# A change to a kernel

A Trainium2 kernel in Tile. Each change is traced through the code before it is run; then its result is given, and at the end why.

## The inputs

From the reference program:

~~~python
D_MODEL = 1024
BATCH = 1
SEQ = 512
DEPTH = 1
D_MIX = D_MODEL
D_PLE = 256
DA = D_MIX // 2
HA = 4
DA_V = DA // HA
DA_QK = DA_V // 2
DB = D_MIX - DA
HB = 16
DB_H = DB // HB
D_IN = 3 * DA + 3 * DB
GRID_W = 64
WIN_R = 8
WIN_C = 16
Q_COLS = 16
K_COLS = 32
ROPE_THETA = 10000.0
EPS = 1e-6
Q_BLOCK = 128
NEG = -1e30
N_GROUPS = 4
EXPERTS_PER_GROUP = 8
N_EXPERTS = N_GROUPS * EXPERTS_PER_GROUP
TOP_K = 2
D_EXPERT = 512
MOE_BLOCK = 128
DEPTH_2 = 2
CTX_LEN = 256
NORM_EPS = 1e-6
N_MIXERS = 2
GQA_HEADS = 16
GQA_KV_HEADS = 4
GQA_GROUP = GQA_HEADS // GQA_KV_HEADS
GQA_HEAD_DIM = 64
GQA_WIDTH = GQA_HEADS * GQA_HEAD_DIM
GQA_KV_WIDTH = GQA_KV_HEADS * GQA_HEAD_DIM
GQA_IN_COLS = 2 * GQA_KV_WIDTH + 2 * GQA_WIDTH
GQA_CTX_COLS = 2 * GQA_KV_WIDTH
MLA_HEADS = 16
MLA_NOPE = 64
MLA_ROPE = 32
MLA_V = 64
MLA_Q_LORA = 384
MLA_KV_LORA = 256
MLA_WIDTH = MLA_HEADS * MLA_V
MLA_CTX_COLS = MLA_KV_LORA + MLA_ROPE
MLA_IN_COLS = MLA_CTX_COLS + MLA_Q_LORA + MLA_WIDTH
def setup_inputs(seed=0):
    out = dict(first_inputs(seed))
    for name, value in second_inputs(seed + 1).items():
        if name != "x":
            out[name + "_2"] = value
    return out
def setup_inputs(seed=0):
    import zlib
    import numpy as np
    out = dict(_drawn_inputs(seed))
    spreads = {}
    factors = {'g_qa': 3.269,
     'g_ka': 3.58,
     'lam_k2': 8.0,
     'g_qb': 8.0,
     'g_kb': 8.0,
     'rpb': 2.919,
     'g_plg': 8.0,
     'g_ple': 6.802,
     'ctx_2': 7.205,
     'c_ctx_2': 2.834,
     'l0_b_mod_2': 8.0,
     'l0_norm_2': 8.0,
     'l0_q_norm_2': 8.0,
     'l0_k_norm_2': 8.0,
     'l1_b_mod_2': 8.0,
     'l1_norm_2': 8.0,
     'l1_kv_a_norm_2': 8.0,
     'l1_q_a_norm_2': 8.0,
     'l1_w_q_b_2': 4.831,
     'l1_q_norm_2': 8.0,
     'l1_k_nope_norm_2': 8.0,
     'l1_k_rope_norm_2': 8.0}
    for name, (base, spread) in spreads.items():
        noise = np.random.default_rng([zlib.crc32(name.encode()), seed]).standard_normal(out[name].shape)
        drawn = base * np.exp(spread * noise) if base else spread * noise
        out[name] = __import__('jax').numpy.asarray(drawn.astype(out[name].dtype))
    for name, factor in factors.items():
        out[name] = (out[name] * factor).astype(out[name].dtype)
    return out
~~~

## The kernel

This version passes the check below. Parts that the changes do not touch are left out, as marked.

~~~python
import math
from contextlib import ExitStack
from itertools import chain
import concourse.bass as bass
import concourse.tile as tile
from concourse import mybir
from concourse.bass import ds
from concourse.masks import make_identity
from concourse._compat import with_exitstack
F32 = mybir.dt.float32
F32R = mybir.dt.float32r
BF16 = mybir.dt.bfloat16
# ... lines 13 to 15 left out
OP = mybir.AluOpType
# ... lines 17 to 19 left out
P = 128
S = 512
NC4 = S // P
D = 1024
# ... lines 24 to 28 left out
EPS = 1e-6
# ... lines 30 to 48 left out
    def hik(self, k):
        return self.t[k // self.per][:, 0, k % self.per]
    def lok(self, k):
        return self.t[k // self.per][:, 1, k % self.per]
    def hi(self, k, c):
        return self.hik(k)[:, c * P:(c + 1) * P]
    def lo(self, k, c):
        return self.lok(k)[:, c * P:(c + 1) * P]
@with_exitstack
def block_kernel(ctx: ExitStack, tc: tile.TileContext, I, out, dbg=None):
    nc = tc.nc
    dbg = dbg or (lambda name, ap: None)
    cst = ctx.enter_context(tc.tile_pool(name="cst", bufs=1))
    pool = {t: ctx.enter_context(tc.tile_pool(name=t, bufs=n)) for t, n in
            (("px", N_X), ("praw", N_RAW), ("pw", N_W), ("py", N_Y), ("pk", N_K), ("p2", N_2))}
    sm = ctx.enter_context(tc.tile_pool(name="sm", bufs=2))
    dr = ctx.enter_context(tc.tile_pool(name="dr", bufs=1, space=DRAM))
    psS = ctx.enter_context(tc.tile_pool(name="psS", bufs=2, space=PSUM))
    psT = ctx.enter_context(tc.tile_pool(name="psT", bufs=2, space=PSUM))
    psD = ctx.enter_context(tc.tile_pool(name="psD", bufs=2, space=PSUM))
    def allocator(p):
        def f(shape, dt=F32, name=p):
            return pool[p].tile(shape, dt, name=name, tag=p)
        return f
    XT, RAW, W, Y, K3, T2 = (allocator(p) for p in pool)
    def SM(shape, tag, dt=F32, bufs=2):
        return sm.tile(shape, dt, name=tag, tag=tag, bufs=bufs)
    def S2():
        return psS.tile([P, 2, 512], F32, name="s2", tag="s2")
    def T1(dt=F32):
        return psT.tile([P, 512], dt, name="t1", tag="t1")
    def D1(dt=F32):
        return psD.tile([P, 512], dt, name="d1", tag="d1")
    def TP(dt=F32):
        return (D1 if beside[0] else T1)(dt)
    beside = [False]
    def ap_of(src, offset, dims):
        return bass.AP(tensor=src.tensor, offset=src.offset + offset, ap=dims)
    def row_bc(src, n, offset=0):
        return ap_of(src, offset, [[0, P], [1, n]])
    def load(dst, src):
        nc.sync.dma_start(dst, src)
    store = load
    def load_row(t, src, n, offset=0):
        load(t[0:1], ap_of(src, offset, [[n, 1], [1, n]]))
        def spread():
            for o in range(0, n, 512):
                m = min(512, n - o)
                ps = T1()[:, :m]
                mm(ps, ones_row, t[0:1, o:o + m], True, True)
                copy(t[:, o:o + m], ps)
        return spread
    def rows(c):
        return slice(c * P, (c + 1) * P)
    def mm(o, l, r, start, stop):
        nc.tensor.matmul(o, l, r, start=start, stop=stop)
    def tr(o, x):
        nc.tensor.transpose(o, x, identr if x.dtype == F32R else ident)
    eng = {"act": nc.scalar, "dve": nc.vector, "pool": nc.gpsimd}
    held = dict.fromkeys(eng, 0.0)
    def busy(**us):
        for e, t in us.items():
            held[e] += t
        top = max(held.values()) - 4.0
        for e in held:
            held[e] = max(held[e], top)
    def share(**us):
        e = min(us, key=lambda e: held[e] + us[e])
        busy(**{e: us[e]})
        return eng[e]
    def kcols(ap):
        return math.prod(ap.shape[1:]) / 1000
    def copy(o, i, on=("act", "dve")):
        us = dict(act=0.06 + 0.83 * kcols(o), dve=0.07 + 1.04 * kcols(o))
        e = share(**{n: us[n] for n in on})
        (e.copy if e is nc.scalar else e.tensor_copy)(o, i)
    def sub_lo(lo, x, hi):
        nc.vector.tensor_tensor(lo, x, hi.bitcast(F32), op=OP.subtract)
    def split2(hi, lo, x):
        e = share(act=0.1 + 0.83 * kcols(hi), dve=0.07 + 0.8 * kcols(hi))
        (e.copy if e is nc.scalar else e.tensor_copy)(hi, x)
        e = share(dve=0.07 + 1.04 * kcols(hi), pool=0.1 + 2.3 * kcols(hi))
        e.tensor_tensor(lo, x, hi.bitcast(F32), op=OP.subtract)
    def rsq(ssq, n, inv_n, pool=True):
        m, y, u = (SM([P, n], t, bufs=3) for t in ("rs_m", "rs_y", "rs_u"))
        nc.vector.tensor_scalar(m, ssq, inv_n, EPS, op0=OP.mult, op1=OP.add)
        if pool and n <= 4:
            nc.gpsimd.tensor_tensor(y, m, mhalf.to_broadcast([P, n]), op=OP.pow)
            return y
        nc.vector.tensor_scalar(y.bitcast(I32), m.bitcast(I32), 1, None, op0=OP.logical_shift_right)
        nc.vector.tensor_scalar(y.bitcast(I32), y.bitcast(I32), -1, 0x5F3759DF, op0=OP.mult, op1=OP.add)
        for _ in range(3):
            nc.vector.scalar_tensor_tensor(u, m, -0.5, y, op0=OP.mult, op1=OP.mult)
            nc.vector.tensor_mul(u, u, y)
            nc.vector.scalar_tensor_tensor(y, u, 1.5, y, op0=OP.add, op1=OP.mult)
        return y
    class Dense:
        def __init__(self, view, nk, ranges, X=None, ntc=NC4, evac=None, ps=None, place=()):
            self.view, self.nk, self.ranges, self.X, self.ntc, self.evac = view, nk, ranges, X, ntc, evac
            self.place, self.fine, self.solo = list(place), 0, None
            self.ncol = sum(n for _, n in ranges)
            self.raw, self.sp, self.ps = [], [], ps or D1
        def load(self, n=None):
            while 2 * len(self.raw) < self.nk and n != 0:
                k0 = 2 * len(self.raw)
                kn = min(2, self.nk - k0)
                t = RAW([P, kn, self.ncol], name="raw")
                o = 0
                for c0, m in self.ranges:
                    load(t[:, :, o:o + m], self.view[:, k0:k0 + kn, c0:c0 + m])
                    o += m
                self.raw.append(t)
                n = n and n - 1
            return self
        def split(self, n=None):
            while len(self.sp) < len(self.raw) and n != 0:
                src = self.raw[len(self.sp)]
                kn = src.shape[1]
                lo_flip[0] += 1
                e = nc.vector if lo_flip[0] % lo_mod[0] == 0 else nc.gpsimd
                if self.solo:
                    hi = [self.solo([P, self.ncol], F32R, name="whi") for _ in range(kn)]
                    for k, t in enumerate(hi):
                        nc.scalar.copy(t, src[:, k])
                else:
                    t = (self.place.pop(0) if self.place else W)(list(src.shape), F32R, name="whi")
                    nc.scalar.copy(t, src)
                    whole = t
                    hi = [t[:, k] for k in range(kn)]
                if self.solo or len(self.sp) < self.fine:
                    lo = [(self.solo or K3)([P, self.ncol], F32R, name="wlo") for _ in range(kn)]
                    for k, t in enumerate(lo):
                        e.tensor_tensor(t, src[:, k], hi[k].bitcast(F32), op=OP.subtract)
                else:
                    t = (self.place.pop(0) if self.place else W)(list(src.shape), F32R, name="wlo")
                    e.tensor_tensor(t, src, whole.bitcast(F32), op=OP.subtract)
                    lo = [t[:, k] for k in range(kn)]
                self.sp.append((hi, lo))
                n = n and n - 1
            return self
        def chunk(self, c):
            o = self.ps()[:, :self.ncol]
            X, nk = self.X, self.nk
            for k in range(nk):
                hi, lo = self.sp[k // 2][0][k % 2], self.sp[k // 2][1][k % 2]
                mm(o, X.hi(k, c), hi, k == 0, False)
                mm(o, X.hi(k, c), lo, False, False)
                mm(o, X.lo(k, c), hi, False, k == nk - 1)
            self.evac(c, o)
    lo_flip, lo_mod = [0], [1]
    def run_blocks(ds_, done=None, nxt=()):
        for _ in blocks(ds_, done, nxt):
            pass
    def blocks(ds_, done=None, nxt=()):
        q = list(ds_) + list(nxt)
        q[0].load().split()
        for i, d in enumerate(ds_):
            n = q[i + 1] if i + 1 < len(q) else None
            for c in range(d.ntc):
                if n is not None and c == max(0, d.ntc - 2):
                    n.load().split()
                d.chunk(c)
                yield
            if done:
                done(i)
                yield
# ... lines 215 to 228 left out
        late = []
        pos = [0, 0]
        def advance(lag):
            if len(late) - pos[0] > lag:
                late[pos[0]][0]()
                pos[0] += 1
            if pos[0] - pos[1] > 1:
                late[pos[1]][1]()
                pos[1] += 1
        cur = make[0]()
        for f in cur[0]:
            f()
        for i in range(len(make)):
            _, n, st, end, lag = cur
            nxt = make[i + 1]() if i + 1 < len(make) else None
            prep = ahead(nxt[0]) if nxt else []
            per = -(-len(prep) // max(1, n - 1))
            for c in range(n):
                if lag > 1:
                    advance(lag - 1)
                st[0](c)
                def values(st=st, c=c, end=end if c == n - 1 else None):
                    st[2](c)
                    if end:
                        end()
                late.append((lambda st=st, c=c: st[1](c), values))
                if lag == 1:
                    advance(lag)
                for f in prep[:per]:
                    f()
                prep = prep[per:]
                yield
            cur = nxt
        while pos[1] < len(late):
            if pos[0] < len(late):
                late[pos[0]][0]()
                pos[0] += 1
            if pos[0] - pos[1] > 1 or pos[0] == len(late):
                late[pos[1]][1]()
                pos[1] += 1
    def prepared(make, others, first):
        for _ in range(first):
            next(others, None)
        prep, *rest = make()
        for f in ahead(prep):
            f()
            next(others, None)
        return lambda: ([], *rest)
    def ahead(prep):
        runs = []
        for f in prep:
            if f.__name__ == "stage":
                runs.append([[f], []])
            else:
                runs[-1][1].append(f)
        out = []
        for i in range(len(runs) + PREP_LEAD):
            if i < len(runs):
                out += runs[i][0]
            if i >= PREP_LEAD:
                out += runs[i - PREP_LEAD][1]
        return out
    def make_X(y, nk, dst=None):
        hi, lo = dst or (XT([P, nk, P], F32R, name=s) for s in ("Xhi", "Xlo"))
        for k0 in range(0, nk, 4):
            kn = min(4, nk - k0)
            ps = T1()
            for k in range(kn):
                tr(ps[:, k * P:(k + 1) * P], y[:, k0 + k::nk])
            pv = ps[:, :kn * P].rearrange("p (k t) -> p k t", k=kn)
            nc.scalar.copy(hi[:, k0:k0 + kn], pv)
            sub_lo(lo[:, k0:k0 + kn], pv, hi[:, k0:k0 + kn])
        return hi, lo
    def make_Xs(ys, nk, place=Y):
        per = 1024 // (nk * P)
        X = []
        for c, y in enumerate(ys):
            if c % per == 0:
                t = [place([P, min(per, len(ys) - c), nk, P], F32R, name=s) for s in ("Xhi", "Xlo")]
            X.append(make_X(y, nk, [u[:, c % per] for u in t]))
# ... lines 309 to 316 stand in the diff
        return g[:, None, :].to_broadcast([P, nh, g.shape[-1]])
    def rope(y, A, Bt, q):
        nh, d = y.shape[1], y.shape[2]
        t = T2([P, nh, d], name="rope_t")
        Bb = bcast_h(Bt, nh)
        for a in range(0, d, 2 * q):
            nc.gpsimd.tensor_tensor(t[:, :, a:a + q], y[:, :, a + q:a + 2 * q], Bb[:, :, a:a + q], op=OP.mult)
            nc.gpsimd.tensor_tensor(t[:, :, a + q:a + 2 * q], y[:, :, a:a + q], Bb[:, :, a + q:a + 2 * q], op=OP.mult)
        nc.vector.tensor_tensor(y, y, bcast_h(A, nh), op=OP.mult)
        nc.vector.tensor_tensor(y, y, t, op=OP.add)
    def head_norm(dst, nh, d, view, finish, other=None, tag="pssq", gain=None):
        st = {}
        def evac(c, ps):
            if c == 0:
                st["ssq"] = SM([P, NC4, nh], tag + str(nh), bufs=2)
            st["n"] = c + 1
            pv, y = view(ps), dst(c)
            nc.scalar.copy(y, pv)
            if other:
                other(c, ps)
            sq = T2([P, nh, d], name="sq")
            nc.scalar.activation(sq, y, AF.Square)
            nc.vector.tensor_reduce(st["ssq"][:, c], sq, op=OP.add, axis=AX.X)
        def done():
            n = st["n"]
            r = rsq(st["ssq"][:, :n].rearrange("p c h -> p (c h)"), n * nh, 1.0 / d)
            r = r.rearrange("p (c h) -> p c h", c=n)
            for c in range(n):
                y = dst(c)
                o = 0
                if gain is not None:
                    o = gain.shape[-1]
                    for h in range(nh):
                        scaled(y[:, h, :o], y[:, h, :o], r[:, c, h:h + 1], gain)
                if o < d:
                    nc.vector.tensor_tensor(y[:, :, o:], y[:, :, o:],
                                            r[:, c].unsqueeze(2).to_broadcast([P, nh, d - o]), op=OP.mult)
                if finish:
                    finish(c, y)
        return evac, done
    def stack(dst, src, ntc, view=None, high=None):
        for c0 in range(0, ntc, 4):
            cn = min(4, ntc - c0)
            ps = TP(F32R)
            for c in range(cn):
                x = src(c0 + c)
                n = x.shape[1]
                tr(ps[:n, c * P:(c + 1) * P], x)
            ps = ps[:n, :cn * P].bitcast(F32)
            if view:
                copy(*view(dst, ps))
            else:
                copy(dst[:, c0 * P:(c0 + cn) * P], ps)
            if high is not None:
                copy(high[:, c0 * P:(c0 + cn) * P], ps[64:])
    ident = cst.tile([P, P], F32, name="ident")
    make_identity(nc, ident)
    identr = cst.tile([P, P], F32R, name="identr")
    nc.vector.tensor_copy(identr, ident)
    mhalf = cst.tile([P, 1], F32, name="mhalf")
    nc.vector.memset(mhalf, -0.5)
    ones1 = cst.tile([P, 1], F32, name="ones1")
    nc.vector.memset(ones1, 1.0)
    ones_row = cst.tile([1, P], F32, name="ones_row")
    nc.vector.memset(ones_row, 1.0)
    junk = cst.tile([P, D], BF16, name="junk")
    bias_d = [dr.tile([16, 16, 15, 32], F32, name=f"bias{j}") for j in range(3)]
    raw_d = [dr.tile([16, 16, 15, 32], F32, name=f"rawb{j}") for j in range(3)]
    xn_d = dr.tile([S, D], F32, name="xn_d")
    h_d = dr.tile([S, D], F32, name="h_d")
    h3_d = dr.tile([S, D], F32, name="h3_d")
    x1_d = dr.tile([S, D], F32, name="x1_d")
    sg_d = dr.tile([S, D], F32, name="sg_d")
    y_d = dr.tile([NBLK, SLOT, D], F32, name="y_d")
    mod_d = [dr.tile([2, 3 * D], F32, name=f"mod{i}") for i in range(2)]
    kv0_d = dr.tile([2, L, 256], F32, name="kv0_d")
    kvc_d = dr.tile([2, L + S, D], F32, name="kvc_d")
    q_d = dr.tile([S, 16 * 96], F32, name="q_d")
    def attn_pair(ntc, nk, prep, scores, v, gate, OT, k_out, lag):
        nkc, n = nk // P, ntc * P
        sums = SM([P, ntc, 2], "asum", bufs=3)
        po, PT = [], []
        prs = {}
        def A(c):
            pr = []
            st = SM([P, 2], "ast", bufs=6)
            s2 = S2() if nk <= 512 else None
            for h in range(2):
# ... lines 405 to 408 left out
                nc.scalar.activation(p, ps, AF.Exp, bias=st[:, h:h + 1],
                                     accum_out=sums[:, c, h:h + 1])
# ... lines 411 to 450 left out
        def end():
            ri = SM([P, ntc, 2], "ari", bufs=3)
# ... lines 453 to 455 left out
            nc.gpsimd.tensor_tensor(gs, gate(), ri.unsqueeze(3).to_broadcast([P, ntc, 2, 64]), op=OP.mult)
# ... lines 457 to 465 left out
    def twice_silu(o, ps, n):
        th = T2([P, n], name="th")
        nc.scalar.activation(th, ps, AF.Tanh, scale=0.5)
# ... lines 469 to 494 left out
        for i, of in ((2, hi), (3, lo))[:t.shape[-2] - 2]:
# ... lines 496 to 557 left out
    def rope_rows(name, gains, go, tab, d, scale=1.0):
        t = cst.tile([P, 2, NC4, d], F32, name=name, tag="rope" + name[1])
        for i in range(2):
            g = gains[:, go + i * d:go + (i + 1) * d]
            nc.vector.scalar_tensor_tensor(t[:, i], tab[:, i], scale, g[:, None, :].to_broadcast([P, NC4, d]),
# ... lines 563 to 574 left out
    def mla_in(X, ntc, ya, kr, kvg, krg, rk, ps=None):
        sq = SM([P, NC4, 2], "msq")
        def evac(c, ps):
            copy(ya[c], ps[:, :256])
            copy(kr[:, c], ps[:, 256:288])
            nc.scalar.activation(junk[:, :256], ya[c], AF.Square, accum_out=sq[:, c, 0:1])
            nc.scalar.activation(junk[:, :32], kr[:, c], AF.Square, accum_out=sq[:, c, 1:2])
        def done():
            rv = rsq(sq[:, :ntc, 0], ntc, 1.0 / 256, False)
            rr = rsq(sq[:, :ntc, 1], ntc, 1.0 / 32, False)
# ... lines 585 to 598 left out
    def router(lg, res):
# ... lines 600 to 629 left out
        def b3(ap, shape):
            return ap.unsqueeze(2).to_broadcast(shape)
# ... lines 632 to 636 left out
        V.tensor_tensor(gv, gv, rev[:, None, :].to_broadcast([P, NC4, 4]), op=OP.mult)
# ... lines 638 to 641 left out
        V.tensor_tensor(pr, el, oh.unsqueeze(2).to_broadcast([P, NC4, 8, 4]), op=OP.mult)
# ... lines 643 to 651 left out
        V.tensor_tensor(ex, ex, vm[:, None, :].to_broadcast([P, 2, NC4]), op=OP.add)
        exf = ex.rearrange("p k c -> p (k c)")
        OH, run = new([P, E, 8], BF16), new([P, E, 8], BF16)
        V.tensor_tensor(OH, b3(i128[:, :E], [P, E, 8]), exf[:, None, :].to_broadcast([P, E, 8]), op=OP.is_equal)
# ... lines 656 to 671 left out
        def table(name, half_, lane, w):
            OG, CG = Y([P, 8, P], F32R, name="og"), SM([P, 8, w], "cg" + name, F32R, bufs=1)
            V.tensor_tensor(CG, i128[:, None, :w].to_broadcast([P, 8, w]), b3(half_, [P, 8, w]), op=OP.is_equal)
            V.tensor_tensor(CG, CG.bitcast(F32), b3(vtok, [P, 8, w]), op=OP.mult)
            V.tensor_tensor(OG, i128[:, None, :].to_broadcast([P, 8, P]), b3(lane, [P, 8, P]), op=OP.is_equal)
# ... lines 677 to 701 left out
        V.tensor_tensor(t, OH, exc[:, None, :].to_broadcast([P, 8, E]), op=OP.mult)
# ... lines 703 to 718 left out
        a, oe = new([P, 16, E]), new([P, 16])
        V.tensor_tensor(a, inc[:, None, :].to_broadcast([P, 16, E]), b3(i128[:, :16], [P, 16, E]), op=OP.is_le)
        V.tensor_reduce(oe, a, op=OP.add, axis=AX.X)
        ovf_e = cst.tile([P, 16], I32, name="ovf_e")
        V.tensor_scalar(ovf_e, oe, E - 1.0, None, op0=OP.min)
        V.tensor_tensor(gs, gl, b3(gm, [P, NC4, 4]), op=OP.subtract)
        nc.scalar.activation(ge, gs, AF.Exp)
        V.tensor_reduce(gsum, ge, op=OP.add, axis=AX.X)
        V.reciprocal(gate, gsum)
        wts = cst.tile([P, 2, NC4], F32, name="wts")
        e2, rd = new([P, NC4]), new([P, NC4])
        V.tensor_tensor(e2, m8[:, :, 1], m8[:, :, 0], op=OP.subtract)
        nc.scalar.activation(e2, e2, AF.Exp)
        V.tensor_scalar(rd, e2, 1.0, None, op0=OP.add)
        V.reciprocal(rd, rd)
        V.tensor_tensor(wts[:, 0], gate, rd, op=OP.mult)
        V.tensor_tensor(wts[:, 1], wts[:, 0], e2, op=OP.mult)
        res.extend((wts, yidx, oidx, ovf_e, novf))
    def ctx_path(cx, ple):
        for c in range(2):
            load(cx[c], I["ctx_2"][rows(c), :])
        A, Bs = mod_row(0, 1, 1), mod_row(0, 1, 0)
        X = ByTok([ada_X(cx[c], A, Bs) for c in range(2)])
        g0 = SM([P, 256], "g0", bufs=1)
        load(g0, row_bc(I["R2"], 256))
        qg, kg = g0[:, 0:64], g0[:, 128:192]
        nc.vector.tensor_scalar(qg, qg, 0.125, None, op0=OP.mult)
        yk = T2([P, 2, 4, 64], name="cyk")
        vc = T2([P, 2, 256], name="cvc")
        def ps():
            return S2()[:, 0]
        def block(d, done=None, fine=CTX_FINE):
            d.fine = fine
            d.load()
            yield
            d.split()
            yield
            for c in range(2):
                d.chunk(c)
            if done:
                done()
            yield
        blk, done = gqa_kv(X, 2, yk, vc, None, ps, kg)
        yield from block(blk, done)
        store(kv0_d[0].rearrange("(c p) n -> p c n", p=P), yk.rearrange("p c h d -> p c (h d)"))
        store(kv0_d[1].rearrange("(c p) n -> p c n", p=P), vc)
        OT = ByFeat([XT([P, 2, 2, L], F32R, name="cot") for _ in range(4)], 2)
        for hk in range(4):
            yq = T2([P, 2, 4, 64], name="cyq")
            sg = T2([P, 2, 256], name="csg")
            blk, done = gqa_group(X, 2, hk, yq, sg, None, ps, qg)
            yield from block(blk, done)
            kS = []
            def pair(pr):
                qS = [[], []]
                prep = split_stack(kS, [yk[:, :, hk]], 2, "k") if pr == 0 else []
                for h in range(2):
                    prep += split_stack(qS[h], [yq[:, :, 2 * pr + h]], 2, "q")
                return attn_pair(2, L, prep, qk_scores(qS, [kS, kS], L), lambda kc, h: vc[:, kc, hk * 64:(hk + 1) * 64],
                                 lambda: sg[:, :, pr * P:(pr + 1) * P].rearrange("p c (h d) -> p c h d", h=2),
                                 OT, 2 * hk + pr, LAG_C)
            yield from group_steps([lambda pr=pr: pair(pr) for pr in range(2)])
        G = mod_row(0, 1, 2)
        wov = I["l0_w_out_2"].rearrange("(c p) n -> p c n", p=P)
        for b in range(2):
            cols = slice(b * 512, (b + 1) * 512)
            def evac(c, ps):
                t = T2([P, 512], name="cy")
                nc.vector.tensor_tensor(t, ps, G[:, cols], op=OP.mult)
                nc.gpsimd.tensor_tensor(cx[c][:, cols], cx[c][:, cols], t, op=OP.add)
            yield from block(Dense(wov, 8, [(b * 512, 512)], OT, 2, evac, ps))
        for c in range(2):
            dbg(f"ctx1_{c}", cx[c])
        A, Bs = mod_row(1, 1, 1), mod_row(1, 1, 0)
        X = ByTok([ada_X(cx[c], A, Bs) for c in range(2)])
        ya = [T2([P, 256], name="cya") for _ in range(2)]
        g1 = Y([P, 896], name="g1")
        load_row(g1, I["R3"], 896)()
        blk, done = mla_in(X, 2, ya, krc, g1[:, 256:512], g1[:, 0:32], None, ps)
        yield from block(blk, done)
# ... lines 799 to 804 stand in the diff
            blk, done = mla_kv(X2, 2, hg, yk, vc, g1[:, 192:256], ps)
            yield from block(blk, done, CTX_FINE if hg < 2 else 0)
            for i, t in ((0, yk.rearrange("p c h d -> p c (h d)")), (1, vc)):
                store(kvc_d[i][:L].rearrange("(c p) n -> p c n", p=P)[:, :, hg * 256:(hg + 1) * 256], t)
            yield
    krc = cst.tile([P, 2, 32], F32, name="krc")
    w_in_v = I["w_in"].rearrange("(p c) n -> p c n", c=8)
    xs = []
    gmix = None
    blk = [Dense(w_in_v, 8, [(b * 512, 512)]) for b in range(6)]
    for c in range(NC4):
        x = Y([P, D], name="xc")
        load(x, I["x"][rows(c), :])
        xs.append(x)
        if c == 0:
            gmix = Y([P, D], name="gmix")
            load(gmix, row_bc(I["g_mix"], D))
            blk[0].load(2)
        if c == 1:
            blk[0].load()
    R1 = Y([P, 576], name="R1")
    load(R1, row_bc(I["R1"], 576))
    tabd = Y([P, 2, NC4, 64], name="tabd")
    load(tabd, I["tab_d"])
    Xt = []
    for c in range(NC4):
        r = row_norm(xs[c], D)
        scaled(xs[c], xs[c], r, gmix)
        Xt.append(make_X(xs[c], 8))
        blk[0].split(1)
    X = ByTok(Xt)
    for d in blk:
        d.X = X
    rq = rope_rows("dq", R1, 0, tabd, 64, 0.125)
    rk = rope_rows("dk", R1, 128, tabd, 64)
    lams = SM([P, 4], "lams", bufs=1)
    lamj = T2([P, 2, 64], name="lamj")
    lam4 = R1[:, 256:512].rearrange("p (a d) -> p a d", a=4)
    nc.vector.tensor_tensor(lamj, lam4[:, 0::2], lam4[:, 1::2], op=OP.mult)
    nc.vector.tensor_reduce(lams[:, 0:2], lamj, op=OP.add, axis=AX.X)
    nc.scalar.activation(lams[:, 0:2], lams[:, 0:2], AF.Exp)
    neglam = cst.tile([P, 1], F32, name="neglam")
    nc.vector.tensor_tensor(lams[:, 2:3], lams[:, 1:2], lams[:, 0:1], op=OP.subtract)
    nc.vector.tensor_scalar(neglam, lams[:, 2:3], -0.2, None, op0=OP.add)
    gsub = cst.tile([P, 1], F32, name="gsub")
    load(gsub, ap_of(I["g_sub"], 0, [[1, P], [1, 1]]))
    nc.vector.tensor_scalar(gsub, gsub, 0.8, None, op0=OP.mult)
    gqk = cst.tile([P, 32], F32, name="gqk")
    nc.vector.scalar_tensor_tensor(gqk, R1[:, 512:544], 32.0 ** -0.5, R1[:, 544:576], op0=OP.mult, op1=OP.mult)
    def two(name):
        t = [Y([P, 2, 512], name=name) for _ in range(2)]
        def f(c):
            return t[c // 2][:, c % 2]
        f.t = t
        return f
    def vh(ps, h):
        return ps.rearrange("p (h d) -> p h d", h=h)
    def vh2(t, h):
        return t.rearrange("p c (h d) -> p c h d", h=h)
    yqa, yka, va = two("yqa"), two("yka"), two("va")
    dones = []
    for i, (y, rt) in enumerate(((yqa, rq), (yka, rk))):
        def fin(c, y_, rt=rt):
            rope(y_, rt[:, 0, c], rt[:, 1, c], 32)
        ev, dn = head_norm(lambda c, y=y: vh(y(c), 8), 8, 64, lambda ps: vh(ps, 8), fin)
        blk[i].evac = ev
        dones.append(dn)
    blk[2].evac = lambda c, ps: copy(va(c), ps)
    dones.append(lambda: None)
    run_blocks(blk[:3], lambda i: dones[i](), blk[3:4])
    zero = T2([P, 512], name="zero")
    nc.gpsimd.memset(zero, 0.0)
    for i in range((NBLK - E) * SLOT // P):
        for g in range(2):
            store(y_d[E + 2 * i:E + 2 * i + 2, :, g * 512:(g + 1) * 512].rearrange("b s n -> (b s) n"), zero)
    colm = cst.tile([P, 3, 32], F32, name="colm")
    load(colm, I["colm"])
    for j, off in enumerate((31, 23, 15)):
        load(raw_d[j].rearrange("c h d k -> (h d) c k"), ap_of(I["rpb"], off, [[64, 240], [-1, 16], [1, 32]]))
        t = Y([P, 30, 32], name="btab")
        load(t, raw_d[j].rearrange("c (a b) d k -> (c a) (b d) k", a=8))
        nc.gpsimd.tensor_tensor(t, t, colm[:, j:j + 1].to_broadcast([P, 30, 32]), op=OP.add)
        store(bias_d[j].rearrange("c (a b) d k -> (c a) (b d) k", a=8), t)
    OT = ByFeat([XT([P, 2, 1, 512], F32R, name="ot") for _ in range(8)], 1)
    def diff_head(h):
# ... lines 890 to 897 left out
        r1 = SM([P, NC4], "dr1", bufs=3)
        po, pms = [], {}
        def A(c):
# ... lines 901 to 905 left out
            t = SM([P, 8], "dst", bufs=4)
            nc.vector.tensor_reduce(t[:, 2:4], ps, op=OP.max, axis=AX.X, negate=True)
            pm = W([P, 2, 512], name="pm")
            for m in range(2):
                nc.scalar.activation(pm[:, m], ps[:, m], AF.Exp, bias=t[:, 2 + m:3 + m],
                                     accum_out=t[:, 4 + m:5 + m])
# ... lines 912 to 931 left out
        def end():
# ... lines 933 to 935 left out
            nc.scalar.activation(o_sq, o_sb, AF.Square)
# ... lines 937 to 940 left out
            ssq = SM([P, NC4], "dssq")
            nc.vector.tensor_tensor(ssq, pq[:, :NC4], r1, op=OP.mult)
            nc.vector.tensor_tensor(ssq, ssq, r1, op=OP.mult)
            r = rsq(ssq, NC4, 1.0 / P)
            nc.vector.tensor_tensor(r, r, r1, op=OP.mult)
            pb = T1()
            for c in range(NC4):
                tr(pb[:, rows(c)], r[:, c:c + 1].to_broadcast([P, P]))
# ... lines 949 to 973 left out
    c2 = SM([P, 2, 8], "c2", bufs=1)
    cth = SM([P, 2, 8], "cth", bufs=1)
    load(c2, I["c2s"])
    nc.vector.memset(cv, 0.0)
    nc.scalar.activation(cth, c2, AF.Tanh, scale=0.5)
    nc.vector.scalar_tensor_tensor(cth, cth, 1.0, c2, op0=OP.add, op1=OP.mult)
    nc.vector.tensor_scalar(cv[:, :, 0:2], cth.rearrange("p i k -> p k i"), 0.5, None, op0=OP.mult)
    def nbr_group(g):
# ... lines 982 to 1009 left out
        po, scs, bias = [], {}, {}
        def A(j):
            bt = (0, 1, 1, 2)[j]
            if bt not in bias:
                b = Y([P, 4, 256], name="bias")
                for i in range(4):
                    load(b[:, i], ap_of(bias_d[bt], 7 * 32 + (4 * g + i) * 480, [[16 * 480, 16], [-32, 8], [1, 256]]))
                bias[bt] = b
            bj = bias[bt]
# ... lines 1019 to 1023 left out
            t = SM([P, 4, 4], "nst", bufs=4)
            for i in range(4):
                nc.vector.tensor_tensor_reduce(out=sc[:, i], in0=ps[:, i], in1=bj[:, i], scale=1.0, scalar=-3e38,
                                               op0=OP.add, op1=OP.max, accum_out=t[:, 0, i:i + 1])
            nc.vector.tensor_scalar(t[:, 1], t[:, 0], -1.0, None, op0=OP.mult)
            for i in range(4):
                nc.scalar.activation(sc[:, i], sc[:, i], AF.Exp, bias=t[:, 1, i:i + 1], accum_out=t[:, 2, i:i + 1])
            nc.vector.reciprocal(t[:, 3], t[:, 2])
            rb = T2([P, 4, 32], name="rb")
            nc.gpsimd.tensor_copy(rb, t[:, 3].unsqueeze(2).to_broadcast([P, 4, 32]))
# ... lines 1034 to 1102 left out
    gfk = SM([P, 8], "gfk", bufs=1)
    load(gfk, ap_of(I["g_ffn"], 0, [[8, P], [1, 8]]))
    nc.vector.tensor_tensor(wr, wr, gfk.unsqueeze(2).to_broadcast([P, 8, 36]), op=OP.mult)
# ... lines 1106 to 1146 left out
    lo_mod[0] = 4
# ... lines 1148 to 1157 left out
    def expert(w, xT, dst, own=None):
# ... lines 1159 to 1166 left out
        nc.scalar.activation(th[:, :256], ps[:, :256], AF.Tanh, scale=0.5)
# ... lines 1168 to 1176 left out
        py = D1()
# ... lines 1178 to 1199 left out
    def overflow():
        n_over = nc.values_load(novf[0:1, 0:1], min_val=0, max_val=8)
        with tc.For_i(0, n_over, 1) as iv:
            r13, r2 = [T2([P, 512], name="wp") for _ in range(3)], [Y([P, D], name="wp") for _ in range(2)]
            ix = SM([P, 1], "oix", I32)
# ... lines 1205 to 1226 left out
    def ple():
# ... lines 1228 to 1236 left out
        for c in range(NC4):
# ... lines 1238 to 1242 left out
            ssq = SM([P, 2], "ussq")
            for b in range(2):
                blks[b].chunk(c)
                nc.scalar.activation(junk[:, :512], us[c][b], AF.Square, accum_out=ssq[:, b:b + 1])
            nc.vector.tensor_tensor(ssq[:, 0:1], ssq[:, 0:1], ssq[:, 1:2], op=OP.add)
            r = rsq(ssq[:, 0:1], 1, 1.0 / D)
# ... lines 1249 to 1332 left out
    def plg_evac(b):
        cols = slice(b * 512, (b + 1) * 512)
        def f(c, ps):
            th = T2([P, 512], name="pth")
            nc.scalar.activation(th, ps, AF.Tanh, scale=0.5)
# ... lines 1338 to 1347 left out
    lo_mod[0] = 1
    run_blocks(b_plg, None, [wkv])
    X = ByTok(Xt)
    R2 = SM([P, 256], "R2", bufs=1)
# ... lines 1352 to 1435 left out
    gn = SM([P, 128], "gn", bufs=1)
# ... lines 1437 to 1443 left out
    sq = SM([P, NC4], "qsq")
    def qa_evac(c, ps):
        copy(yqa[c], ps)
        nc.scalar.activation(junk[:, :384], yqa[c], AF.Square, accum_out=sq[:, c:c + 1])
# ... lines 1448 to 1481 left out
    def qa_done():
        r = rsq(sq, NC4, 1.0 / 384)
# ... lines 1484 to 1491 left out
    lo_mod[0] = 4
# ... lines 1493 to 1545 left out
    lo_mod[0] = 1
# ... lines 1547 to 1563 left out
        cc, sc = tables(S, rot // 2, tok % 64)
# ... lines 1565 to 1617 left out
~~~

## The check

Each version is built for the chip and then run in the instruction-level simulator with its race detector on. The run must end, and the outputs must be finite and agree with the reference within bounds. A version can fail by a data race, a semaphore race, a deadlock, NaN or inf, wrong values, a read of memory that it has not written, or a refusal by the build. The simulator fills memory that was never written with NaN and refuses most reads of bytes that still belong to an earlier tile. Tile gives a tile its slot at its first write; tiles of one tag take their slots in the order in which the code first writes them, while other ready work may be reordered; a deadlock over slots is found when the kernel is built.

## Change 1, to the kernel above

~~~diff
--- before.py
+++ after.py
@@ -309,8 +309,10 @@
         return ByTok(X)
     def row_norm(x, n):
         ssq = SM([P, 1], "ssq1", bufs=4)
-        nc.scalar.activation(junk[:, :n], x, AF.Square, accum_out=ssq)
-        return rsq(ssq, 1, 1.0 / n)
+        nc.scalar.activation(junk[:, :n], x, AF.Square, scale=n ** -0.5, accum_out=ssq)
+        r = SM([P, 1], "rn", bufs=4)
+        nc.gpsimd.tensor_scalar(r, ssq, EPS, -0.5, op0=OP.add, op1=OP.pow)
+        return r
     def scaled(y, x, r, g):
         nc.vector.scalar_tensor_tensor(y, x, r, g, op0=OP.mult, op1=OP.mult)
     def bcast_h(g, nh):
@@ -799,6 +801,7 @@
         X2 = make_Xs(ya, 2)
         for hg in range(4):
             if hg == 2:
+                lo_mod[0] = 1
                 yield from ple()
             yk = T2([P, 2, 4, 64], name="cyk")
             vc = T2([P, 2, 256], name="cvc")
~~~

### Trace

1. Diff, in order.
   - Hunk 1, `row_norm`: the Square activation gains `scale=n ** -0.5`. The `rsq(ssq, 1, 1.0 / n)` call goes, and with it the tags `rs_m`, `rs_y` and `rs_u` for this caller. A new `SM([P, 1], "rn", bufs=4)` is written by `nc.gpsimd.tensor_scalar(r, ssq, EPS, -0.5, op0=OP.add, op1=OP.pow)` and returned.
   - Hunk 2, `ctx_path`: `lo_mod[0] = 1` is set at `hg == 2`, just before `yield from ple()`. No PSUM bank, shape or index changes in either hunk.

2. Arithmetic of hunk 1. The Trainium skill's ScalarE page gives `func(scale * in + bias)`, so scale acts before the square. For n = 1024 the scale is 1/32, exact in binary, and each term is x²/1024. The accumulated ssq is therefore already the mean. The old path computed `ssq * inv_n + EPS` on the vector engine and then, as n <= 4 and pool is True, `pow` with `mhalf` = -0.5 on gpsimd. The new path computes (mean + EPS) to the power -0.5. Is a factor 1/n applied twice or lost? No: it sits in scale only, and rsq's inv_n is gone.

3. Does the bf16 `junk` output damage the sum? The accumulator adds the fp32 results, and ssq is an SM tile with default F32. The store to `junk[:, :1024]` fills its D = 1024 columns and is a discard, as before. Smaller squares in junk matter to nobody.

4. Operand legality of the new gpsimd instruction. r and ssq are both `[P, 1]` F32 in the SBUF pool `sm`, so the ban on PSUM for GpSimd is not touched. EPS and -0.5 are immediates. Is `pow` available on that engine? The printed `nc.gpsimd.tensor_tensor(y, m, mhalf..., op=OP.pow)` is the very ALU op on the same engine, though in the two-tensor form. The Trainium skill does not say whether the scalar form takes pow; this leaves a small doubt, with no line that refuses it. The base is mean + 1e-6, always positive, so pow gives no NaN from a negative base.

5. Who writes before each read? ssq is written by the activation's accum_out on ScalarE and then read by gpsimd: a cross-engine read that Tile tracks through the tile and guards with a semaphore. r is written by gpsimd and read in `scaled` as the per-partition scalar of `nc.vector.scalar_tensor_tensor`, likewise tracked. Only one gpsimd instruction is involved, so no core reads partitions that another core wrote.

6. Slots of `rn`. In the printed x loop, trip c = 0 first-writes slot 0, and `scaled(xs[c], xs[c], r, gmix)` consumes it in the same trip. Trip 1 takes slot 1 and trip 3 takes slot 3. A later call, for instance through `ada_X`, reuses slot 0 after its reader is done. Formerly the result lived in `rs_y` with 3 slots shared with every other rsq caller; now it has 4 slots of its own. Holding four results at once would fit, where three was the old limit. The body of `ada_X` is left out, but the allowance only grows. ssq1 keeps 4 slots; its last reader is now gpsimd rather than the vector engine, and that read depends on nothing but ssq and a free rn slot. Thus no new circular wait shows. Space: four 4-byte columns, padded, is a small growth.

7. Hunk 2 name. `lo_mod` is the list `[1]` of the enclosing function, and item assignment inside the generator does not rebind it. In `split`, `lo_flip[0] % lo_mod[0] == 0` with modulus 1 is always true, so `e = nc.vector`. With modulus 4, flips 1, 2, 3 went to gpsimd and flip 4 to the vector engine. Either choice issues the same `e.tensor_tensor(t, src, whole.bitcast(F32), op=OP.subtract)`.

8. Does the move to the vector engine break anything? Modulus 1 is the initial value, so this instruction already runs there for early weights. Both inputs are full 128-partition SBUF tiles starting at partition 0, one quadrant, so the different-quadrant hang does not apply. The output is SBUF F32R either way. The order of first writes of tags `pw` and `pk` follows code order, and the engine choice leaves it as it was; dependencies on raw, hi and lo tiles are also identical.

9. Persistence. The value stays 1 until a later `lo_mod[0] = 4`; depending on how the generator is interleaved, more splits go to the vector engine. Where ctx_path is advanced is left out, but every outcome is an engine assignment, so timing alone changes.

10. Weighing. The riskiest new access is r crossing from gpsimd to `scaled`; Tile's tracking of `rn` with 4 slots closes it. Residual doubt lies with the scalar pow on gpsimd. The forecast is a pass.

Verdict before the run: it passes the check (chance of passing: 88 in 100).

### Result

The version was refused by the build.

~~~text
AssertionError: tensor_scalar on nc.gpsimd: op0=add and op1=pow must each be one of bypass, add, subtract, mult, max, min, is_equal, is_gt, is_ge, is_le, is_lt, the Pool engine's TENSOR_SCALAR op set (neuron-cc: NCC_IXCG966 "Instruction engine check failed (Pool)"; a bit-vector op pair is a Vector-engine-only form there, NCC_IBIR766). not_equal and the bit-vector ops run on nc.vector.tensor_scalar; divide, pow, mod and abs_max on neither engine's tensor_scalar
  line 1618, in kernel: block_kernel(tc, I, out)
  line 834, in block_kernel: r = row_norm(xs[c], D)
  line 314, in row_norm: nc.gpsimd.tensor_scalar(r, ssq, EPS, -0.5, op0=OP.add, op1=OP.pow)
~~~

## Trying a fix

Step 4 of the trace named the doubt, whether the scalar form takes pow on gpsimd, and let it pass. The message settles it: line 314, reached from line 834, pairs op0=add with op1=pow, and pow is on neither engine's tensor_scalar. The add of EPS may stay in tensor_scalar; the power needs the tensor_tensor form that rsq uses.

~~~diff
--- before.py
+++ after.py
@@ -312,5 +312,6 @@
         nc.scalar.activation(junk[:, :n], x, AF.Square, scale=n ** -0.5, accum_out=ssq)
         r = SM([P, 1], "rn", bufs=4)
-        nc.gpsimd.tensor_scalar(r, ssq, EPS, -0.5, op0=OP.add, op1=OP.pow)
+        nc.vector.tensor_scalar(ssq, ssq, EPS, None, op0=OP.add)
+        nc.gpsimd.tensor_tensor(r, ssq, mhalf, op=OP.pow)
         return r
     def scaled(y, x, r, g):
~~~

The add in place on the vector engine and the two-tensor pow with mhalf are both forms that rsq already runs, so the refusal goes. The scale of n ** -0.5 still supplies the mean. Tile orders the accumulator write, the add and the pow through ssq, and mhalf is written before the first call of row_norm. No tile is added. The extra vector splits set by lo_mod in ctx_path remain the untested part, though they change only the engine. Chance of passing: 90 in 100.

The patched version passed the check.

The run confirms that the pow is accepted in its two-tensor form and that the patched version agrees with the reference; it was not run on a chip. The patch cures the fault. It gives up the fused add and pow, so `row_norm` again has a vector instruction before the gpsimd one, but keeps the `scale`, the `rn` tile and the second hunk. That hunk passed together with the rest. The forecast's "both forms that rsq already runs" is not exact: `rsq` pairs `op0=OP.mult` with `op1=OP.add`, and the lone add with `None` stands in the line for `neglam`.

## Why change 1 failed

The deciding rule comes from the message: an ALU op must be in the op set of the instruction form on the engine that runs it, and for `tensor_scalar` on GpSimd it is checked while the code is traced, before anything is simulated. What protected `row_norm` before the change was its call of `rsq`, which left only the multiply and the add to `tensor_scalar` and raised to the power in a separate instruction, with the exponent held in the tile `mhalf`.

On a chip. The build refuses this version, so no program exists and nothing reaches a chip.

The trace in hindsight. Step 4 went wrong. It met the right line and asked whether `pow` is available, then took the `tensor_tensor` form as support for the scalar form. An op accepted in one instruction was assumed legal in another on the same engine. Step 4 then rested on "no line that refuses it", which is the absence of a rule, and step 10 ranked the doubt below the cross-engine read of `r`.

The printed code held a hint, though not the list itself: `rsq` spends a separate instruction and a constant tile on the power, and no other printed `tensor_scalar` uses pow.

The arithmetic of step 2 holds, and the patched version, which keeps that scale, agrees with the reference.

To carry over. When a change folds an operation into another instruction form, check the op against that form's own list on that engine: `pow` in a GpSimd `tensor_tensor` does not make `pow` legal in `tensor_scalar`.
